# A change to a kernel

A Trainium2 kernel in raw Bass. Each change is traced through the code before it is run; then its result is given, and at the end why.

## The inputs

From the reference program:

~~~python
D_MODEL = 1024
BATCH = 1
SEQ = 256
DEPTH = 1
CHUNK = 64
ATT_HEADS = 8
HEAD_DIM = 64
ATT_WIDTH = ATT_HEADS * HEAD_DIM
LRU_WIDTH = D_MODEL - ATT_WIDTH
LRU_BLOCKS = 8
LRU_BLOCK_DIM = LRU_WIDTH // LRU_BLOCKS
CONV_WIDTH = 4
LRU_C = 8.0
Q_BLOCK = 128
N_GROUPS = 4
EXPERTS_PER_GROUP = 8
TOP_K_INNER = 2
D_EXPERT = 256
RMS_EPS = 1e-6
IN_SIZES = (ATT_WIDTH, ATT_WIDTH, ATT_WIDTH, ATT_HEADS, LRU_WIDTH, LRU_WIDTH)
IN_COLS = sum(IN_SIZES)
DEPTH_2 = 4
N_MIXERS = 3
D_FF = 2816
NORM_EPS = 1e-6
HALF_STEP = 0.5
ML_HEADS = 4
ML_DQK = D_MODEL // 8
ML_DV = D_MODEL // 4
ML_CHUNK = 64
ML_CONV = 4
ML_GATE_CAP = 15.0
ML_IN = 2 * ML_HEADS * ML_DQK + 2 * ML_HEADS * ML_DV + 2 * ML_HEADS
RW_HEAD = 64
RW_HEADS = D_MODEL // RW_HEAD
RW_LORA_W = 64
RW_LORA_A = 64
RW_LORA_G = 128
RW_LN_EPS = 64e-5
RT_HEADS = 4
RT_DK = D_MODEL // RT_HEADS
RT_DV = 2 * RT_DK
RT_CHUNK = 128
RT_ROPE_BASE = 10000.0
RT_IN = 2 * RT_HEADS * RT_DK + 2 * RT_HEADS * RT_DV
F32 = jnp.float32
def setup_inputs(seed=0):
    out = dict(first_inputs(seed))
    for name, value in second_inputs(seed + 1).items():
        if name != "x":
            out[name + "_2"] = value
    return out
def setup_inputs(seed=0):
    import zlib
    import numpy as np
    out = dict(_drawn_inputs(seed))
    spreads = {}
    factors = {'b_a': 8.0, 'b_x': 4.278, 'b_group': 2.821}
    for name, (base, spread) in spreads.items():
        noise = np.random.default_rng([zlib.crc32(name.encode()), seed]).standard_normal(out[name].shape)
        drawn = base * np.exp(spread * noise) if base else spread * noise
        out[name] = jnp.asarray(drawn.astype(out[name].dtype))
    for name, factor in factors.items():
        out[name] = (out[name] * factor).astype(out[name].dtype)
    return out
~~~

## The kernel

This version passes the check below. Parts that the changes do not touch are left out, as marked.

~~~python
from contextlib import ExitStack
import concourse.bass as bass
import numpy as np
from concourse import mybir
F32, F32R, I32 = mybir.dt.float32, mybir.dt.float32r, mybir.dt.int32
ACT, ALU = mybir.ActivationFunctionType, mybir.AluOpType
AX = mybir.AxisListType.X
P, T, D = 128, 256, 1024
KT, TT = D // P, T // P
RING, BANKS = 3, 4
PW = 256
EPS = 1e-6
# ... lines 13 to 16 left out
GROUPS, PER_GROUP = 4, 8
# ... lines 18 to 22 left out
RW_HEADS, RW_N, RW_CHUNK = 16, 64, 64
VEC = {}
# ... lines 25 to 28 left out
    VEC[_name] = (_at, _rows)
    _at += _rows
VEC_ROWS = _at
VEC_TILES = -(-VEC_ROWS // P)
# ... lines 33 to 40 left out
CON_COLS = _at
# ... lines 42 to 74 left out
class Counts:
# ... lines 76 to 81 left out
        self.lows = 0
# ... lines 83 to 90 left out
        self.end = "load"
        self.times = 1.0
        self.late = []
        self.home = 0
    @property
    def quarter(self):
        return 4 * self.x if self.end in ("plain", "norm") else 4 * (self.x - 1)
    def crossed(self):
        if self.end in ("plain", "norm"):
            self.x += 1
            self.sums += 1
        if self.end == "norm":
            self.adds += 1
            self.gain += 1
        self.x_stats += 1
        self.end = "ready"
    def norm(self, low=True):
        self.norms += 1
        self.lows += low
    def ends(self, kind, times=1.0, home=0):
        self.end, self.times, self.late, self.home = kind, times, [self.p - 2, self.p - 1], home
# ... lines 112 to 119 left out
def block_kernel(nc, d, out, consts, decays):
    ctx = ExitStack()
    with ctx:
        def sem(name):
            return ctx.enter_context(nc.semaphore(name))
# ... lines 125 to 131 left out
        X = sb("X", [P, TT, D])
        act_at = top[0]
        act_both = sb("act_both", [P, KT, 2 * T], F32R)
        act_hi, act_lo = act_both[:, :, 0:T], act_both[:, :, T:2 * T]
# ... lines 136 to 138 left out
        w_hi = sb("w_hi", [P, RING, KT * PW], F32R)
        w_lo = sb("w_lo", [P, RING, KT * PW], F32R)
        gain_offset = [top[0]]
        gain = sb("gain", [P, D])
        vecs = sb("vecs", [P, VEC_TILES * P])
        con = sb("con", [P, CON_COLS])
# ... lines 145 to 148 left out
        ssq = sb("ssq", [P, 8])
        msq = sb("msq", [P, 4])
        rstd = sb("rstd", [P, 4])
# ... lines 152 to 154 left out
        scratch = sb("scratch", [P, TT, D])
        silu_out = sb("silu_out", [P, 2, 2 * T])
        gated = sb("gated", [P, 2, 2 * T])
        diag = gated[:, 0, 0:TT * P].rearrange("p (t c) -> p t c", t=TT)
        work0 = top[0]
        assert work0 < nc.sbuf_usable_end
        def layout(prefix, *specs, at=None):
            a = work0 if at is None else at
            made = []
            for name, shape, *dt in specs:
                made.append(nc.alloc_sbuf_tensor_at(f"{prefix}_{name}", shape, dt[0] if dt else F32, offset=a))
# ... lines 166 to 169 left out
        def home_of(at):
            if at not in homes:
                homes[at] = [nc.alloc_sbuf_tensor_at(f"home_{part}{at}", [P, KT * PW], F32R, offset=work0 + at + j * KT * PW * 4)
                             for j, part in enumerate(("hi", "lo"))]
            return homes[at]
        bank = [ctx.enter_context(nc.psum_tensor(f"bank{i}", [P, 512], F32)) for i in range(BANKS)]
        acc = [ctx.enter_context(nc.psum_tensor(f"acc{i}", [P, 512], F32)) for i in range(BANKS)]
        raw_loaded = [sem(f"raw_loaded{i}") for i in range(RING)]
        hi_made = sem("hi_made")
        lo_made = sem("lo_made")
        tensor_done = sem("tensor_done")
        evacuated = [sem(f"evacuated{i}") for i in range(BANKS)]
        acc_done = sem("acc_done")
# ... lines 183 to 189 stand in the diff
        diag_ready = sem("diag_ready")
        turned = sem("turned")
        norm_hi = sem("norm_hi")
        normed = sem("normed")
        first_turned = sem("first_turned")
# ... lines 195 to 202 left out
        ident_loaded, consts_loaded = sem("ident_loaded"), sem("consts_loaded")
        cleared = sem("cleared")
        mix_loaded, mix_turned, mix_ready = sem("mix_loaded"), sem("mix_turned"), sem("mix_ready")
# ... lines 206 to 211 left out
        class Order:
            def __init__(self, eng, name):
                self.eng, self.sem, self.n = eng, order[name], 0
            def __call__(self, ins):
                self.n += 1
                ins.then_inc(self.sem, 1)
                self.eng.wait_ge(self.sem, self.n)
# ... lines 219 to 224 left out
        ident = C("ident")
        def sp_panel(sp, p, slot, views):
            if not isinstance(p, int) or p >= RING:
                sp.wait_ge(lo_made, p - (RING - 1))
# ... lines 229 to 236 left out
        def act_split(act, slot, loads, used, size=KT * PW, rows=P):
            act.wait_ge(raw_loaded[slot], 16 * loads)
            if used is not None:
                act.wait_ge(tensor_done, used)
            act.activation(w_hi[0:rows, slot, 0:size], raw[0:rows, slot, 0:size], ACT.Copy).then_inc(hi_made, 1)
        def dve_split(dve, p, slot, size=KT * PW, rows=P):
            dve.wait_ge(hi_made, p + 1)
            dve.tensor_tensor(w_lo[0:rows, slot, 0:size], raw[0:rows, slot, 0:size],
                              w_hi[0:rows, slot, 0:size].bitcast(F32), ALU.subtract).then_inc(lo_made, 1)
# ... lines 246 to 259 left out
        def wait_evacuated(eng, n):
            eng.wait_ge(evacuated[n % BANKS], n // BANKS + 1)
# ... lines 262 to 265 left out
        def pe_columns_T(pe, b, slot, hi=act_hi, lo=act_lo, wait=None):
# ... lines 267 to 285 left out
        def pe_columns_tok(pe, b, slot, hi=act_hi, lo=act_lo):
            for t in range(TT):
                for k in range(KT):
                    w, tok = slice(k * PW, k * PW + PW), slice(t * P, t * P + P)
# ... lines 290 to 292 left out
        def pe_narrow_half(pe, n, t, a, cols, wait=None):
            for k in range(KT):
                if wait:
                    wait(k)
                tok = slice(t * P, t * P + P)
# ... lines 298 to 306 left out
        def pe_rows(pe, slot, k0, start, hi=mix_hi, lo=mix_lo):
            for k in range(2):
                for t in range(TT):
                    for half in range(2):
                        w, tok = slice(k * D + half * 512, k * D + half * 512 + 512), slice(t * P, t * P + P)
# ... lines 312 to 314 left out
        def pe_last_rows(pe, panels, ready):
            for t in range(TT):
                tok = slice(t * P, t * P + P)
# ... lines 318 to 320 left out
                for k in range(2):
                    for half in range(2):
                        w = slice(k * D + half * 512, k * D + half * 512 + 512)
                        last = split_product(pe, acc[2 * t + half][:, :], hi[:, k0 + k, tok], lo[:, k0 + k, tok],
                                             w_hi[:, slot, w], w_lo[:, slot, w], False, False)
# ... lines 326 to 330 left out
                for half in range(2):
                    for k in range(2):
                        w = slice(k * D + half * 512, k * D + half * 512 + 512)
                        last = split_product(pe, acc[2 * t + half][:, :], hi[:, k0 + k, tok], lo[:, k0 + k, tok],
                                             w_hi[:, slot, w], w_lo[:, slot, w], False, k == 1)
                    last.then_inc(tensor_done if t == half == 1 else acc_done, 1)
        def pe_project(pe, c, panels, columns, first=0, **more):
            for j in range(first, panels):
                p, n = c.p + j, c.n + j
                pe.wait_ge(lo_made, p + 1)
# ... lines 341 to 351 stand in the diff
            def acc_sum(q):
                if q < 3:
                    act.wait_ge(acc_done, 3 * c.sums + q + 1)
                else:
                    act.wait_ge(tensor_done, c.e)
                if q >= 2:
                    act.wait_ge(acc_summed, 4 * c.adds + q - 1)
                act.activation(silu_out[:, q % 2, :], acc[q][:, :], ACT.Square,
                               scale=1.0 / (32.0 * c.times), accum_out=ssq[:, q:q + 1]).then_inc(acc_summed, 1)
            def x_sum(t):
                wait_x(act, c, t, 0)
                act.activation(scratch[:, t, 0:512], X[:, t, 0:512], ACT.Square, scale=1.0 / 32.0,
                               accum_out=ssq[:, 4 + 2 * t:5 + 2 * t]).then_inc(x_summed_act, 1)
            def spread(t):
                act.wait_ge(x_rstd, 2 * c.x_stats + t + 1)
                act.activation(diag[:, t, :], ident, ACT.Copy, scale=rstd[:, 2 + t:3 + t]).then_inc(diag_ready, 1)
            def high(t):
                for j in range(KT // 2):
                    act.wait_ge(turned, 8 * c.norms + 4 * t + j + 1)
                    for m in range(2):
                        k = 2 * j + m
                        last = act.activation(dst[:, k, t * P:t * P + P], turn_place(c, t, k), ACT.Copy,
                                              scale=vecs[:, g + k:g + k + 1])
                    last.then_inc(norm_hi, 1)
            def next_panel(i):
                for p in c.late[i:i + 1] if late else []:
                    if p + RING < TOTAL_PANELS:
                        act_split(act, (p + RING) % RING, loads(p + RING), c.e, *ODD.get(p + RING, ()))
            if norm:
                acc_sum(0)
                acc_sum(1)
            if home is not None:
                q = c.late[0] + RING
                act.wait_ge(raw_loaded[q % RING], 16 * loads(q))
# ... lines 386 to 394 stand in the diff
                spread(0)
            if norm:
                acc_sum(3)
            if c.end == "summed":
# ... lines 399 to 407 stand in the diff
                    next_panel(0)
# ... lines 409 to 424 stand in the diff
                    q, cols = 2 * t + half, slice(half * 512, half * 512 + 512)
                    dve.wait_ge(acc_summed, 4 * c.adds + q + 1)
                    dve.tensor_tensor(scratch[:, t, cols], acc[q][:, :], gain[:, cols], ALU.mult).then_inc(acc_scaled, 1)
            def add(t):
                if c.end == "norm":
                    dve.wait_ge(acc_rstd, 2 * c.adds + t + 1)
                    for half in range(2):
                        x, cols = X[:, t, half * 512:half * 512 + 512], slice(half * 512, half * 512 + 512)
                        dve.wait_ge(acc_scaled, 4 * c.adds + 2 * t + half + 1)
                        dve.scalar_tensor_tensor(x, scratch[:, t, cols], rstd[:, t:t + 1], x, ALU.mult,
                                                 ALU.add).then_inc(x_quarter, 1)
                elif c.end == "plain":
# ... lines 437 to 440 left out
                    for half in range(2):
                        x = X[:, t, half * 512:half * 512 + 512]
                        dve.tensor_tensor(x, x, acc[2 * t + half][:, :], ALU.add).then_inc(x_quarter, 1)
            def x_sum(t):
                if c.end != "summed":
                    wait_x(dve, c, t, 1)
                    dve_x_sum(dve, t)
            def lower(t):
                for j in range(KT // 2):
                    dve.wait_ge(norm_hi, 8 * c.norms + 4 * t + j + 1)
                    for m in range(2):
                        k, tok = 2 * j + m, slice(t * P, t * P + P)
                        last = dve.scalar_tensor_tensor(act_lo[:, k, tok], turn_place(c, t, k), vecs[:, g + k:g + k + 1],
                                                        act_hi[:, k, tok].bitcast(F32), ALU.mult, ALU.subtract)
                    last.then_inc(normed, 1)
            def next_panel(i):
                for p in c.late[i:i + 1] if late else []:
                    dve_ahead(dve, p)
            norm = c.end == "norm"
# ... lines 460 to 463 left out
            if norm and g is None:
                gained(1)
                add(1)
                c.crossed()
                return
            x_sum(0)
            if norm:
                gained(1)
                if g is not None and low:
                    lower(0)
# ... lines 474 to 481 stand in the diff
                    next_panel(0)
                else:
                    q = c.late[0] + RING
                    dve.wait_ge(hi_made, q + 1)
# ... lines 486 to 502 stand in the diff
                pool.tensor_tensor(rstd[:, out:out + 1], msq[:, out:out + 1], exponent[:, 0:1], ALU.pow).then_inc(ready, 1)
            for t in range(TT):
                if c.end == "norm":
                    pool.wait_ge(acc_summed, 4 * c.adds + 2 * t + 2)
                    rstd_of(2 * t, t, EPS / c.times ** 2, acc_rstd)
                    if not norm:
                        continue
                pool.wait_ge(x_summed_act, 2 * c.x_stats + t + 1)
                pool.wait_ge(x_summed_dve, 2 * c.x_stats + t + 1)
                rstd_of(4 + 2 * t, 2 + t, EPS, x_rstd)
            c.crossed()
# ... lines 514 to 519 stand in the diff
            pe.wait_ge(diag_ready, 2 * c.norms + t + 1)
            for k in range(KT):
                if k in (4, 6):
                    if t == 0:
                        pe_result_free(pe, c.n + k // 2)
                    elif low:
                        pe.wait_ge(normed, 8 * c.lows + k // 2 + 1)
                    else:
                        pe.wait_ge(norm_hi, 8 * c.norms + k // 2 + 1)
                last = pe.matmul(turn_place(c, t, k), X[:, t, k * P:k * P + P], diag[:, t, :], start=True, stop=True)
                if k % 2:
                    last.then_inc(turned, 1)
        def pe_cross(pe, c, low=True):
            for t in range(TT):
                pe_turn(pe, c, t, low)
            c.crossed()
            c.norm(low)
        def after_norm(pe, c, t):
            def wait(k):
                if k % 2 == 0:
                    pe.wait_ge(normed, 8 * (c.lows - 1) + 4 * t + k // 2 + 1)
            return wait
        def pe_half(pe, b, weights, t, wait=None):
            for k in range(KT):
                if wait:
                    wait(k)
                w, tok = slice(k * PW, k * PW + PW), slice(t * P, t * P + P)
                last = split_product(pe, bank[b][:, t * PW:t * PW + PW], act_hi[:, k, tok], act_lo[:, k, tok],
                                     weights[0][:, w], weights[1][:, w], k == 0, k == KT - 1)
            return last
        def pe_half_part(pe, b, weights, t, low):
            for k in range(KT):
                dst, w, tok = bank[b][:, t * PW:t * PW + PW], slice(k * PW, k * PW + PW), slice(t * P, t * P + P)
                if low:
                    pe.matmul(dst, act_hi[:, k, tok], weights[1][:, w], start=False, stop=k == KT - 1)
# ... lines 555 to 560 stand in the diff
            home = home if c.end == "norm" else None
            if home is not None:
                second = home_of(home)
            pe_turn(pe, c, 0)
            c.lows += 1
            pe_result_free(pe, n)
            pe.wait_ge(lo_made, p + 1)
            pe_half(pe, n % BANKS, first, 0, after_norm(pe, c, 0))
            if home is None:
                c.lows -= 1
                pe_turn(pe, c, 1)
                c.lows += 1
            pe_result_free(pe, n + 1)
            if home is None:
                pe.wait_ge(lo_made, p + 2)
                pe_half(pe, (n + 1) % BANKS, second, 0)
            else:
                pe.wait_ge(hi_made, p + 2)
                pe_half_part(pe, (n + 1) % BANKS, second, 0, False)
                c.lows -= 1
                pe_turn(pe, c, 1)
                c.lows += 1
                pe.wait_ge(lo_made, p + 2)
                pe_half_part(pe, (n + 1) % BANKS, second, 0, True)
            pe_half(pe, n % BANKS, first, 1, after_norm(pe, c, 1)).then_inc(tensor_done, 1)
            pe_half(pe, (n + 1) % BANKS, second, 1).then_inc(tensor_done, 1)
            c.lows -= 1
            c.crossed()
            c.norm()
        def pool_load_gain(pool, c, src):
            if c.gain:
                pool.wait_ge(x_quarter, 4 * c.x)
# ... lines 593 to 612 left out
        def pe_units(pe, c, units):
            p0, r0 = c.p, c.n
            def pair(p, off, u0, i, between=None):
                for j in range(2):
                    pe.wait_ge(lo_made, p + (j + 1))
# ... lines 618 to 630 left out
            def down(p, off, i2, u_mod, start):
                pe.wait_ge(lo_made, p + 1)
# ... lines 633 to 649 left out
            def ready(i):
                pe.wait_ge(lo_made, p0 + tail + i)
                pe.wait_ge(hidden_ready, c.hidden + units - 1 + i)
            pe_last_rows(pe, [((p0 + tail - 1 + i) % RING, mix_hi, mix_lo, 2 * ((units + i) % 2)) for i in range(2)], ready)
        def act_units(act, c, units):
            p0, r0, e0 = c.p, c.n, c.e
            def cross(u, h, j, i):
                for m in range(2):
                    r = r0 + 2 + 4 * (u - 1) + 2 * j + m
                    act.wait_ge(tensor_done, 10 * i + (e0 + 2 + 5 * (u - 1) + 2 * j + m + 1))
                    act.activation(scratch[:, h, (2 * j + m) * T:(2 * j + m + 1) * T], bank[r % BANKS][:, T:2 * T],
                                   ACT.Copy).then_inc(cross_copied, 1)
            def silu(u, h, i):
                act.wait_ge(gate_summed, 4 * i + (2 * c.silus + 2 * u))
                act.activation(silu_out[:, h, :], gated[:, h, :], ACT.Silu).then_inc(silu_ready, 1)
            def cast(u, h, i):
                act.wait_ge(product_made, 4 * i + (2 * c.silus + 2 * u))
                act.activation(mix_hi[:, 2 * h:2 * h + 2, :].rearrange("p a b -> p (a b)"), gated[:, h, :],
                               ACT.Copy).then_inc(hi_done, 1)
# ... lines 669 to 673 left out
            act.activation(silu_out[:, 0, :], bank[r0 % BANKS][:, :], ACT.Silu).then_inc(evacuated[r0 % BANKS], 1)
# ... lines 675 to 677 left out
            act.activation(mix_hi[:, 0:2, :].rearrange("p a b -> p (a b)"), acc[0][:, :], ACT.Copy).then_inc(hi_done, 1)
# ... lines 679 to 698 left out
        def dve_units(dve, c, units):
# ... lines 700 to 719 left out
            def low(h, u):
                dve.wait_ge(hi_done, u + (hi0 + 1))
                dve.tensor_tensor(mix_lo[:, 2 * h:2 * h + 2, :].rearrange("p a b -> p (a b)"), gated[:, h, :],
                                  mix_hi[:, 2 * h:2 * h + 2, :].rearrange("p a b -> p (a b)").bitcast(F32),
                                  ALU.subtract).then_inc(hidden_ready, 1)
# ... lines 725 to 731 left out
            dve.tensor_tensor(mix_lo[:, 0:2, :].rearrange("p a b -> p (a b)"), acc[0][:, :],
                              mix_hi[:, 0:2, :].rearrange("p a b -> p (a b)").bitcast(F32),
                              ALU.subtract).then_inc(hidden_ready, 1)
# ... lines 735 to 766 left out
        for name, (first, rows) in VEC.items():
# ... lines 768 to 788 left out
        (f_w,) = layout("setup_f", ("w", [P, KT, F_ROWS]), at=work0 + 8192)
        f_hi, f_lo = layout("setup_f2", ("hi", [P, KT, F_ROWS], F32R), ("lo", [P, KT, F_ROWS], F32R), at=work0 + 12288)
        f_loads = [(f_w[:, :, at:at + ATT_HEADS], d["w_in"][0].rearrange("(k p) c -> p k c", p=P)[:, :, 3 * ATT_W:3 * ATT_W + 8])
                   for at in (0, 64)]
        MIX_ROWS = VEC["mix_norm"][1]
# ... lines 794 to 813 stand in the diff
            def done(self, ins, key, rep=0):
                assert self.count == rep * self.size + self.at[key], (key, self.count)
                self.count += 1
                ins.then_inc(self.sem, 1)
            def wait(self, eng, key, rep=0):
                eng.wait_ge(self.sem, rep * self.size + self.at[key] + 1)
# ... lines 820 to 840 left out
        att_act = Steps("att_act", ["f_exp", "lam_exp", "f_ln", "lam_ln"] + [("gates", j) for j in range(4)]
                        + [("powers", j) for j in range(4)] + [("exp", h) for h in range(4)] + ["sqrt"]
                        + [("exp", 4), ("exp", 5), ("lru_high", 0), ("lru_high", 1), ("high", 0), ("high", 1), ("exp", 6),
                           ("exp", 7), ("high", 2), ("high", 3)])
# ... lines 845 to 852 left out
        def att_moved(c):
            c.p += 14; c.n += len(A_RES); c.e += len(A_EV) + 2
            c.ends("plain")
            c.late = []
        def sp_att(sp, c):
            w = d["w_in"][0].rearrange("(k p) c -> p k c", p=P)
# ... lines 859 to 865 stand in the diff
                    for dst, src in f_loads:
                        sp.dma_start(dst, src).then_inc(f_loaded, 16)
                sp_panel(sp, p, p % RING, [(col_view(p % RING), w[:, :, at:at + PW])])
            w = d["w_out"][0].rearrange("(j k p) c -> j p k c", p=P, k=2)
            for j, rows in enumerate(A_OUT):
                p = c.p + len(A_PANELS) + j
                sp_panel(sp, p, p % RING, [(row_view(p % RING), w[rows])])
        def pool_att(pool, c):
# ... lines 874 to 878 left out
            for first in (0, 64):
                pool.dma_start(b_rows[first:first + ATT_HEADS, :],
                               d["b_forget"][0].rearrange("(h a) -> h a", a=1)).then_inc(b_loaded, 16)
            pool.wait_ge(consts_loaded, 16)
            pool.wait_ge(x_rstd, 2)
            for odd, key in enumerate(("even", "odd")):
                rows = slice(0, ATT_HEADS) if odd else slice(64, 64 + ATT_HEADS)
                pick = ident[rows, (0 if odd else 64) + odd:(0 if odd else 64) + ATT_HEADS:2]
# ... lines 887 to 895 left out
            for odd, key in enumerate(("c_even", "c_odd")):
                rows = slice(0, ATT_HEADS) if odd else slice(64, 64 + ATT_HEADS)
                att_pool.done(pool.tensor_copy(kz[rows, odd::2, :], f_c[rows, :].unsqueeze(1).to_broadcast([ATT_HEADS, 4, T])),
                              key)
# ... lines 900 to 906 stand in the diff
                last = pe.transpose(acc[0][:, j * P:j * P + P], rows_in[:, j, :], ident)
            last.then_inc(vec_turned, 1)
            def result(*key):
                pe_result_free(pe, N[key])
                return bank[N[key] % BANKS]
            def done(last):
                last.then_inc(tensor_done, 1)
            def project(x, j):
                p = c.p + A_PAN[x, j]
                pe.wait_ge(lo_made, p + 1)
# ... lines 917 to 946 left out
            def out_rows(j):
                p = c.p + len(A_PANELS) + j
                pe.wait_ge(lo_made, p + 1)
# ... lines 950 to 992 left out
            def ready(i):
                pe.wait_ge(lo_made, c.p + 13 + i)
                for pair in (2 * i, 2 * i + 1):
                    wait_evacuated(pe, N["values", pair])
# ... lines 997 to 1008 stand in the diff
                return bank[N[key] % BANKS]
            def read(last, *key):
                last.then_inc(evacuated[N[key] % BANKS], 1)
            def copy(dst, src, **more):
                return act.activation(dst, src, ACT.Copy, **more)
            def projected(x, j):
                pair = got(x, j)[:, :].rearrange("p (m t) -> p m t", m=2)
                if x in "qk":
                    for h in range(2):
                        rows, heads = slice(64 * h, 64 * h + 64), slice(4 * j + h, 4 * j + 4, 2)
                        last = copy((qz if x == "q" else kz)[rows, heads, :], pair[rows], scale=0.125 if x == "q" else 1.0)
                elif x == "v":
                    last = copy(v_tok[:, :, j * PW:j * PW + PW], pair)
                elif x == "gate":
# ... lines 1023 to 1051 left out
            def high(pair):
                att_act.done(copy(mix_hi[:, pair, :], got("values", pair)[:, 0:T]), ("high", pair))
# ... lines 1054 to 1057 left out
            act.activation(f_hi[:, :, :], f_w[:, :, :], ACT.Copy).then_inc(f_high, 1)
# ... lines 1059 to 1066 left out
            act.wait_ge(consts_loaded, 16)
# ... lines 1068 to 1081 left out
            act.activation(narrow_hi[:, :, :], narrow[:, :, :], ACT.Copy).then_inc(narrow_high, 1)
# ... lines 1083 to 1105 left out
            high(0)
            high(1)
# ... lines 1108 to 1112 left out
            high(2)
            act_split(act, (c.p + 13) % RING, loads(c.p + 13), E["out", 0])
            turned_copy(6)
            turned_copy(7)
            high(3)
# ... lines 1118 to 1130 stand in the diff
            def ahead(x, j):
                q = c.p + A_PAN[x, j] + RING
                dve_split(dve, q, q % RING)
            def conv(pair):
                wait_evacuated(dve, N["rec", pair])
# ... lines 1136 to 1165 left out
            def low(pair):
                att_act.wait(dve, ("high", pair))
# ... lines 1168 to 1171 left out
            dve.tensor_tensor(f_lo[:, :, :], f_w[:, :, :], f_hi[:, :, :].bitcast(F32), ALU.subtract).then_inc(f_low, 1)
            dve.wait_ge(vec_turned, 1)
            dve.tensor_copy(vecs[:, MIX_ROWS:], acc[0][:, MIX_ROWS:VEC_TILES * P]).then_inc(vec_ready, 1)
# ... lines 1175 to 1199 left out
            dve.tensor_tensor(narrow_lo[:, :, :], narrow[:, :, :], narrow_hi[:, :, :].bitcast(F32),
                              ALU.subtract).then_inc(narrow_low, 1)
# ... lines 1202 to 1307 left out
        def sp_moe(sp, c):
# ... lines 1309 to 1311 left out
            sp.wait_ge(lo_made, MOE_PANEL)
            sp.wait_ge(order_known, 1)
            first = [sp.value_load(g_id[0:1, r:r + 1], min_val=0, max_val=GROUPS - 1) * PER_GROUP for r in range(GROUPS)]
            for (kind, u), p in MOE_PAN.items():
                at = (p - MOE_PANEL) % RAW_RING
                if p >= MOE_PANEL + RAW_RING:
                    sp.wait_ge(lo_made, p - (RAW_RING - 1))
# ... lines 1319 to 1321 left out
        def pe_moe(pe, c):
# ... lines 1323 to 1365 left out
            for j in range(4):
                b = result("share", j)
                for h in range(2):
                    e = 2 * j + h
                    for t in range(TT):
                        last = pe.matmul(b[:, h * T + t * P:h * T + t * P + P], combine[:, t, e:e + 1].to_broadcast([P, P]),
                                         ident, start=True, stop=True)
# ... lines 1373 to 1379 left out
            def columns(kind, u):
                p = MOE_PAN[kind, u]
                slot = p % RING
                pe.wait_ge(lo_made, p + 1)
# ... lines 1384 to 1397 left out
            def half_rows(u, half):
                p, e, r = MOE_PAN["D", u], u % PER_GROUP, u // PER_GROUP
                slot = p % RING
                if half == 0:
                    pe.wait_ge(lo_made, p + 1)
# ... lines 1403 to 1410 left out
            def rows(u):
                p = MOE_PAN["D", u]
                pe.wait_ge(lo_made, p + 1)
# ... lines 1414 to 1456 left out
        def act_moe(act, c):
# ... lines 1458 to 1464 left out
            def split(p, used):
# ... lines 1466 to 1471 left out
                act.activation(w_hi[:, p % RING, :], moe_slab(p), ACT.Copy).then_inc(hi_made, 1)
            def ahead(kind, u):
                split(MOE_PAN[kind, u] + RING, E[kind, u])
            def gather(r, half):
                b = got("gather", r, half)
                for j in range(4):
                    k = 4 * half + j
                    last = act.activation(moe_xhi[:, r - 1, k * P:k * P + P], b[:, j * P:j * P + P], ACT.Copy,
                                          scale=vecs[:, g + k:g + k + 1])
# ... lines 1481 to 1486 left out
            for i, ranks in enumerate(((0, 2), (2, 3))):
                b = got("back", i)
                act.activation(moe_back[:, ranks[0]:ranks[1], :].rearrange("p a t -> p (a t)"),
                               b[:, 0:(ranks[1] - ranks[0]) * T], ACT.Copy).then_inc(evacuated[N["back", i] % BANKS], 1)
            split(MOE_PANEL, c.e)
            for j in range(4):
                b = got("share", j)
                act.activation(share[:, 2 * j:2 * j + 2, :].rearrange("p a t -> p (a t)"), b[:, :],
                               ACT.Copy).then_inc(evacuated[N["share", j] % BANKS], 1)
            split(MOE_PANEL + 1, c.e)
            split(MOE_PANEL + 2, c.e)
            def hidden_hi(u):
                h = u % 2
                if u < DENSE:
                    wait_evacuated(act, N["U", u])
                    act.activation(mix_hi[:, 2 * h:2 * h + 2, :].rearrange("p a b -> p (a b)"), gated[:, h, :],
                                   ACT.Copy).then_inc(hi_done, 1)
                else:
                    got("T", u)
                    act.activation(mix_hi[:, 2 * h:2 * h + 2, 0:P], part[h][:, 0:2 * P].rearrange("p (a b) -> p a b", a=2),
                                   ACT.Copy).then_inc(hi_done, 1)
            def outputs(u):
                r = u // PER_GROUP - 1
                for half, kind in enumerate(("D0", "D")):
                    got(kind, u)
                    act.activation(moe_xhi[:, r, half * 512:half * 512 + 512], outs[half][:, :],
                                   ACT.Copy).then_inc(out_hi, 1)
# ... lines 1514 to 1523 left out
            for u in range(DENSE, EXPERTS):
# ... lines 1525 to 1528 left out
                act.activation(silu_out[:, u % 2, 0:PW], part[u % 2][:, 0:PW], ACT.Silu).then_inc(silu_made, 1)
# ... lines 1530 to 1539 left out
        def dve_moe(dve, c):
# ... lines 1541 to 1560 left out
            def split(p):
# ... lines 1562 to 1564 left out
                dve.wait_ge(hi_made, p + 1)
                dve.tensor_tensor(w_lo[:, p % RING, :], moe_slab(p), w_hi[:, p % RING, :].bitcast(F32),
                                  ALU.subtract).then_inc(lo_made, 1)
# ... lines 1568 to 1596 left out
            dve.tensor_tensor(e_all[:, :, :], inner[:, :, :], over(small[:, 2, :], TT, 8),
                              ALU.subtract).then_inc(router, 1)
# ... lines 1599 to 1655 left out
            def product(u):
# ... lines 1657 to 1665 left out
                else:
                    r, e = u // PER_GROUP - 1, u % PER_GROUP
                    dve.wait_ge(silu_made, u - DENSE + 1)
                    dve.scalar_tensor_tensor(gated[:, h, 0:PW], silu_out[:, h, 0:PW], weight[:, r, e:e + 1],
                                             part[h][:, PW:2 * PW], ALU.mult, ALU.mult).then_inc(product_ready, 1)
            def hidden_lo(u):
                h = u % 2
                dve.wait_ge(hi_done, hi0 + u + 1)
                if u < DENSE:
                    dve.tensor_tensor(mix_lo[:, 2 * h:2 * h + 2, :].rearrange("p a b -> p (a b)"), gated[:, h, :],
                                      mix_hi[:, 2 * h:2 * h + 2, :].rearrange("p a b -> p (a b)").bitcast(F32),
                                      ALU.subtract).then_inc(hidden_ready, 1)
                else:
                    dve.tensor_tensor(mix_lo[:, 2 * h:2 * h + 2, 0:P], part[h][:, 0:2 * P].rearrange("p (a b) -> p a b", a=2),
                                      mix_hi[:, 2 * h:2 * h + 2, 0:P].bitcast(F32), ALU.subtract).then_inc(hidden_ready, 1)
            def outputs(u):
                r = u // PER_GROUP - 1
                for half in range(2):
                    cols = slice(half * 512, half * 512 + 512)
                    dve.wait_ge(out_hi, 2 * r + half + 1)
                    dve.tensor_tensor(moe_xlo[:, r, cols], outs[half][:, :], moe_xhi[:, r, cols].bitcast(F32),
                                      ALU.subtract).then_inc(out_lo, 1)
# ... lines 1688 to 1731 left out
        def dve_final(dve, c):
            dve_cross(dve, c)
            dve.wait_ge(gain_loaded, 16 * (c.gain + 1))
            for t in range(TT):
                dve.wait_ge(x_rstd, 2 * (c.x_stats - 1) + t + 1)
                for half in range(2):
                    cols = slice(half * 512, half * 512 + 512)
                    dve.scalar_tensor_tensor(X[:, t, cols], X[:, t, cols], rstd[:, 2 + t:3 + t], gain[:, cols],
                                             ALU.mult, ALU.mult).then_inc(x_quarter, 1)
                dve.wait_ge(x_quarter, 4 * c.x + 2 * t + 2)
# ... lines 1742 to 1773 left out
        def pe_out_panels(pe, c, panels, ready, src):
            for j in range(panels - 2):
                pe.wait_ge(lo_made, c.p + j + 1)
# ... lines 1777 to 1903 left out
        def act_ml(act, c, r):
# ... lines 1905 to 1961 left out
            for h in range(4):
                b = got("num", h)
                for t in range(TT):
                    last = act.activation(ml_qk[:, 2 * h + t, :], b[:, t * T:t * T + T], ACT.Square,
                                          scale=ml_rd[:, t, h:h + 1], accum_out=ml_ss[:, t, h:h + 1])
                ml_act.done(last, f"squares{h}", r)
            ml_pool.wait(act, "rs", r)
            for h in range(2):
                for t in range(TT):
                    last = act.activation(scratch[:, t, h * ML_DV:(h + 1) * ML_DV], acc[h][:, t * T:t * T + T], ACT.Copy,
                                          scale=ml_rs[:, t, h:h + 1])
                ml_act.done(last, f"scaled{h}", r)
            projected("o", 2)
            def high(j):
                ml_dve.wait(act, f"out{j}", r)
                ml_act.done(act.activation(mix_hi[:, 2 * j:2 * j + 2, :], ml_o[:, 2 * j:2 * j + 2, :], ACT.Copy), f"high{j}", r)
# ... lines 1978 to 2217 left out
        def act_rt(act, c):
# ... lines 2219 to 2233 left out
            def squares(h):
                for t in range(TT):
                    act.wait_ge(tensor_done, E["y", h, t])
                    last = act.activation(silu_out[:, 0, :], rt_y(h, t)[:, :], ACT.Square,
                                          accum_out=rt_ss[:, 2 * h + t:2 * h + t + 1])
# ... lines 2239 to 2242 left out
            def high(h):
                rt_dve.wait(act, f"mixed{h}")
                for i in range(2):
                    hi, lo, k = rt_out(4 * h + 2 * i)
                    act.activation(hi[:, k:k + 2, :], rt_g[:, 4 * h + 2 * i:4 * h + 2 * i + 2, :],
                                   ACT.Copy).then_inc(hi_done, 1)
# ... lines 2249 to 2323 left out
                dve.wait_ge(tensor_done, E["S", h])
# ... lines 2325 to 2403 left out
        L, CHUNKS = RW_CHUNK, T // RW_CHUNK
# ... lines 2405 to 2422 left out
        RW_PAN = {"k": 0, "l1": 4, "l2": 5, "r": 6, "v": 10, "out": 14}
# ... lines 2424 to 2495 left out
        def pe_rw(pe, c):
# ... lines 2497 to 2503 left out
            def mix_ready(x):
# ... lines 2505 to 2572 left out
            for ch in range(CHUNKS):
                tok = slice(ch * L, ch * L + L)
# ... lines 2575 to 2660 left out
            def out_rows(j, t, halves=(0, 1)):
                p, tok = c.p + RW_PAN["out"] + j, slice(t * P, t * P + P)
# ... lines 2663 to 2688 left out
        def act_rw(act, c):
            late, p0 = c.late, c.p
# ... lines 2691 to 2698 left out
            def high(x, quarters=range(4)):
                i = RW_MIXES.index(x)
                if i >= 2 and 0 in quarters:
                    act.wait_ge(tensor_done, E[{"a": ("k", 3), "g": ("l1", "w"), "r": ("l1", "a"), "v": ("l1", "g")}[x]])
                for q in quarters:
                    act.wait_ge(rw_mixed, 4 * i + q + 1)
                    act.activation(rw_set(x)[0][:, 2 * q:2 * q + 2, :], rw_mix(x)[:, 2 * q:2 * q + 2, :],
                                   ACT.Copy).then_inc(rw_mhi, 1)
# ... lines 2707 to 2727 left out
            def second(x, dst, v):
# ... lines 2729 to 2851 left out
        def dve_rw(dve, c):
# ... lines 2853 to 2984 left out
            for ch in range(CHUNKS):
# ... lines 2986 to 2994 left out
                tok = slice(ch * L, ch * L + L)
# ... lines 2996 to 3014 left out
                    read(dve.tensor_tensor(yt, yt, x[:, :], ALU.add), "X", ch, l)
                    rw_dve.done(dve.tensor_tensor(eight(z), eight(acc[ch][:, :]), mask(f"level{l + 1}"), ALU.mult),
                                ("link", ch, l + 1))
            def spread(a, n):
                return a.unsqueeze(2).to_broadcast([P, n, RW_N])
# ... lines 3020 to 3035 left out
            def scale(*part):
# ... lines 3037 to 3039 left out
                rw_dve.done(dve.tensor_tensor(y, y, spread(rw_var[:, part[0], k0:k1], k1 - k0), ALU.mult), ("scale", *part))
            def out(*part):
                k0, k1 = rw_cols(part)
                ch = part[0]
                tok = slice(ch * L, ch * L + L)
# ... lines 3045 to 3055 left out
            def state(ch, half):
                cols = slice(256 * half, 256 * half + 256)
                new, old = rw_S[:, (ch + 1) % 2, cols], rw_S[:, ch % 2, cols]
                end = rw_end[:, 4 * half:4 * half + 4, ch:ch + 1].to_broadcast([P, 4, RW_N])
                dve.wait_ge(tensor_done, E["S", ch, half])
# ... lines 3061 to 3110 left out
            rw_pool.done(pool.tensor_tensor(norm, norm, exponent[:, 0:32], ALU.pow), "norm")
# ... lines 3112 to 3128 left out
                    rw_pool.done(pool.tensor_tensor(v, v, exponent[:, 0:k1 - k0], ALU.pow), ("rstd", *part))
# ... lines 3130 to 3140 left out
        at = 0
# ... lines 3142 to 3148 left out
        def _(sp):
# ... lines 3150 to 3160 left out
        def _(pool):
# ... lines 3162 to 3171 left out
        def _(act):
# ... lines 3173 to 3182 left out
        def _(dve):
# ... lines 3184 to 3193 left out
        def _(pe):
# ... lines 3195 to 3222 left out
~~~

## The check

Each version is built for the chip and then run in the instruction-level simulator with its race detector on. The run must end, and the outputs must be finite and agree with the reference within bounds. A version can fail by a data race, a semaphore race, a deadlock, NaN or inf, wrong values, a read of memory that it has not written, or a refusal by the build. The simulator fills memory that was never written with NaN and refuses most reads of bytes that still belong to an earlier tile. The race detector takes semaphore waits and drains, with what follows from them, as order. Queue order serves between TensorE's matmuls and transposes, except in the row-tile case below; on another engine it does not order a compute instruction's write after an earlier compute instruction's read, whatever the distance. It also counts as data races, when nothing orders them, two engines on one PSUM bank and 32-partition quadrant, reads included; two matmuls from different row tiles of one tiling mode into one bank and quadrant; and two Pool instructions in which different Q7 cores both read or both write the same 16 partitions, the cores being counted from each operand's start partition. A wait on an engine's compute instruction covers its earlier compute instructions. Most reads of SBUF or PSUM bytes last written under another tensor's name are refused, padding included.

## Change 1, to the kernel above

~~~diff
--- before.py
+++ after.py
@@ -183,7 +183,8 @@
         acc_scaled = sem("acc_scaled")
         acc_summed = sem("acc_summed")
         acc_rstd = sem("acc_rstd")
-        x_loaded = sem("x_loaded")
+        x_loaded = [sem(f"x_loaded{t}") for t in range(TT)]
+        warmer_ready = sem("warmer_ready")
         x_quarter = sem("x_quarter")
         x_summed_act, x_summed_dve = sem("x_summed_act"), sem("x_summed_dve")
         x_rstd = sem("x_rstd")
@@ -341,11 +342,8 @@
                 pe_result_free(pe, n)
                 columns(pe, n % BANKS, p % RING, **(more if j == 0 else {})).then_inc(tensor_done, 1)
         def wait_x(eng, c, t, half):
-            if c.end == "load":
-                eng.wait_ge(x_loaded, 16)
-            else:
-                eng.wait_ge(x_quarter, c.quarter + 2 * t + half + 1)
-        def act_cross(act, c, g=None, dst=act_hi, low=True, late=True, between=None, home=None):
+            eng.wait_ge(x_quarter, c.quarter + 2 * t + half + 1)
+        def act_cross(act, c, g=None, dst=act_hi, low=True, late=True, home=None):
             norm = c.end == "norm"
             home = home if norm else None
             last = norm and g is None
@@ -386,9 +384,6 @@
                 act.activation(home_of(home)[0][:, :], raw[:, q % RING, :], ACT.Copy).then_inc(hi_made, 1)
             if not last:
                 x_sum(0)
-            if between:
-                x_sum(1)
-                between(0)
             if norm:
                 acc_sum(2)
             if g is not None:
@@ -399,9 +394,7 @@
                 x_sum(1)
             if g is not None:
                 high(0)
-            if between:
-                between(1)
-            elif not last and c.end != "summed":
+            if not last and c.end != "summed":
                 x_sum(1)
             if g is not None:
                 if home is None:
@@ -409,16 +402,39 @@
                 spread(1)
                 high(1)
                 next_panel(1)
-                if between:
-                    between(2)
                 c.late = []
             c.crossed()
             if g is not None:
                 c.norm(low)
+        def act_load(act, c, g):
+            def spread(t):
+                act.wait_ge(x_rstd, t + 1)
+                act.activation(diag[:, t, :], ident, ACT.Copy, scale=rstd[:, 2 + t:3 + t]).then_inc(diag_ready, 1)
+            def high(t):
+                for j in range(KT // 2):
+                    act.wait_ge(turned, 4 * t + j + 1)
+                    for k in (2 * j, 2 * j + 1):
+                        last = act.activation(act_hi[:, k, t * P:t * P + P], turn_place(c, t, k), ACT.Copy,
+                                              scale=vecs[:, g + k:g + k + 1])
+                    last.then_inc(norm_hi, 1)
+            act.wait_ge(x_loaded[0], 16)
+            act.activation(scratch[:, 0, 0:512], X[:, 0, 0:512], ACT.Square, scale=1.0 / 32.0,
+                           accum_out=ssq[:, 4:5]).then_inc(x_summed_act, 1)
+            act.wait_ge(ident_loaded, 16)
+            act.wait_ge(mix_ready, 1)
+            spread(0)
+            act_split(act, 0, 1, None)
+            spread(1)
+            high(0)
+            act_split(act, 1, 1, None)
+            high(1)
+            act_split(act, 2, 1, None)
+            c.crossed()
+            c.norm()
         def dve_x_sum(dve, t):
             dve.scalar_tensor_tensor(scratch[:, t, 512:D], X[:, t, 512:D], 1.0 / D, X[:, t, 512:D], ALU.mult, ALU.mult,
                                      accum_out=ssq[:, 5 + 2 * t:6 + 2 * t]).then_inc(x_summed_dve, 1)
-        def dve_cross(dve, c, g=None, low=True, late=True, between=None, home=None):
+        def dve_cross(dve, c, g=None, low=True, late=True, home=None):
             home = home if c.end == "norm" else None
             def gained(t):
                 for half in range(2):
@@ -474,8 +490,6 @@
             add(1)
             x_sum(1)
             if g is not None:
-                if between:
-                    between(0)
                 if low and not norm:
                     lower(0)
                 if home is None:
@@ -486,17 +500,39 @@
                     dve.wait_ge(x_rstd, 2 * c.x_stats + 2)
                     dve.tensor_tensor(home_of(home)[1][:, :], raw[:, q % RING, :], home_of(home)[0][:, :].bitcast(F32),
                                       ALU.subtract).then_inc(lo_made, 1)
-                if between:
-                    between(1)
                 if low:
                     lower(1)
                 next_panel(1)
-                if between:
-                    between(2)
                 c.late = []
             c.crossed()
             if g is not None:
                 c.norm(low)
+        def dve_load(dve, c, g):
+            def lower(t):
+                for j in range(KT // 2):
+                    dve.wait_ge(norm_hi, 4 * t + j + 1)
+                    for k in (2 * j, 2 * j + 1):
+                        tok = slice(t * P, t * P + P)
+                        last = dve.scalar_tensor_tensor(act_lo[:, k, tok], turn_place(c, t, k), vecs[:, g + k:g + k + 1],
+                                                        act_hi[:, k, tok].bitcast(F32), ALU.mult, ALU.subtract)
+                    last.then_inc(normed, 1)
+            dve.wait_ge(mix_turned, 1)
+            dve.tensor_copy(vecs[:, 0:MIX_ROWS], acc[3][:, 0:MIX_ROWS]).then_inc(mix_ready, 1)
+            dve.wait_ge(x_loaded[0], 16)
+            dve_x_sum(dve, 0)
+            dve.wait_ge(x_loaded[1], 16)
+            dve_x_sum(dve, 1)
+            dve.wait_ge(x_summed_act, 1)
+            dve.scalar_tensor_tensor(scratch[:, 1, 0:512], X[:, 1, 0:512], 1.0 / D, X[:, 1, 0:512], ALU.mult, ALU.mult,
+                                     accum_out=ssq[:, 6:7]).then_inc(x_summed_act, 1)
+            dve.wait_ge(mix_ready, 1)
+            dve_split(dve, 0, 0)
+            lower(0)
+            lower(1)
+            dve_split(dve, 1, 1)
+            dve_split(dve, 2, 2)
+            c.crossed()
+            c.norm()
         def pool_cross(pool, c, norm=True, low=True):
             def rstd_of(a, out, eps, ready):
                 own_pool(pool.tensor_scalar(msq[:, out:out + 1], ssq[:, a:a + 1], ssq[:, a + 1:a + 2], eps, ALU.add, ALU.add))
@@ -514,6 +550,8 @@
             if norm:
                 c.norm(low)
         def turn_place(c, t, k):
+            if c.end == "load":
+                return acc[2 * t + k // 4][:, k % 4 * P:k % 4 * P + P]
             b = acc[2 * t + k // 2] if k < 4 else bank[(c.n + k // 2) % BANKS]
             return b[:, k % 2 * P:k % 2 * P + P]
         def pe_turn(pe, c, t, low=True):
@@ -555,6 +593,34 @@
                 else:
                     pe.matmul(dst, act_hi[:, k, tok], weights[0][:, w], start=k == 0, stop=False)
                     pe.matmul(dst, act_lo[:, k, tok], weights[0][:, w], start=False, stop=False)
+        def pe_load(pe, c):
+            p, n = c.p, c.n
+            first, second = ((w_hi[:, q % RING, :], w_lo[:, q % RING, :]) for q in (p, p + 1))
+            for t in range(TT):
+                pe.wait_ge(diag_ready, t + 1)
+                for k in range(KT):
+                    last = pe.matmul(turn_place(c, t, k), X[:, t, k * P:k * P + P], diag[:, t, :], start=True, stop=True)
+                    if k % 2:
+                        last.then_inc(turned, 1)
+            dst = bank[n % BANKS][:, 0:PW]
+            for k in range(KT):
+                pe.wait_ge(hi_made, p + 1)
+                pe.wait_ge(norm_hi, k // 2 + 1)
+                pe.matmul(dst, act_hi[:, k, 0:P], first[0][:, k * PW:k * PW + PW], start=k == 0, stop=False)
+            pe.wait_ge(lo_made, p + 1)
+            for k in range(KT):
+                pe.matmul(dst, act_hi[:, k, 0:P], first[1][:, k * PW:k * PW + PW], start=False, stop=False)
+            for k in range(KT):
+                pe.wait_ge(normed, k // 2 + 1)
+                pe.matmul(dst, act_lo[:, k, 0:P], first[0][:, k * PW:k * PW + PW], start=False, stop=k == KT - 1)
+            c.lows += 1
+            pe_half(pe, n % BANKS, first, 1, after_norm(pe, c, 1)).then_inc(tensor_done, 1)
+            pe.wait_ge(lo_made, p + 2)
+            pe_half(pe, (n + 1) % BANKS, second, 0)
+            pe_half(pe, (n + 1) % BANKS, second, 1).then_inc(tensor_done, 1)
+            c.lows -= 1
+            c.crossed()
+            c.norm()
         def pe_cross_halves(pe, c, home=None):
             p, n = c.p, c.n
             first, second = ((w_hi[:, q % RING, :], w_lo[:, q % RING, :]) for q in (p, p + 1))
@@ -794,20 +860,27 @@
         def act_setup(act):
             act.dma_start(con[:, 0:P], consts[:, 0:P]).then_inc(ident_loaded, 16)
             act.dma_start(*vec_loads[0]).then_inc(mix_loaded, 16)
-            act.dma_start(X[:, :, :], d["x"][0].rearrange("(t p) c -> p t c", p=P)).then_inc(x_loaded, 16)
-            act.dma_start(con[:, P:], consts[:, P:]).then_inc(consts_loaded, 16)
+            for t in range(TT):
+                act.dma_start(X[:, t, :], d["x"][0, t * P:t * P + P, :]).then_inc(x_loaded[t], 16)
             act.wait_ge(cleared, 1)
             act.activation(silu_out[:, 0, 0:32], exponent[:, :], ACT.Square)
         def dve_setup(dve):
             dve.memset(exponent[:, :], -0.5).then_inc(cleared, 1)
+            dve.memset(gated[:, 1, :], 0.0).then_inc(warmer_ready, 1)
             dve.memset(rows_in[:, VEC_TILES - 1, :], 0.0).then_inc(cleared, 1)
             dve.memset(f_w[:, :, :], 0.0).then_inc(cleared, 1)
         def pe_setup(pe):
+            def warmer(n):
+                for _ in range(n):
+                    pe.matmul(acc[2][:, :], gated[:, 1, 0:P], gated[:, 1, :], start=True, stop=True)
+            pe.wait_ge(warmer_ready, 1)
+            warmer(2)
             pe.wait_ge(ident_loaded, 16)
             pe.wait_ge(mix_loaded, 16)
             pe.matmul(acc[3][:, 0:MIX_ROWS], rows_in[0:MIX_ROWS, 0, :], ident[0:MIX_ROWS, 0:MIX_ROWS], start=True,
                       stop=True).then_inc(mix_turned, 1)
             pe.wait_ge(mix_ready, 1)
+            warmer(3)
         class Steps:
             def __init__(self, name, steps):
                 self.sem, self.at, self.size, self.count = sem(name), {k: i for i, k in enumerate(steps)}, len(steps), 0
@@ -859,7 +932,10 @@
             for j, (part, half) in enumerate(A_PANELS):
                 p = c.p + j
                 at = IN_A[part] + half * PW
+                if j == 1:
+                    sp.wait_ge(x_loaded[0], 16)
                 if j == RING:
+                    sp.dma_start(con[:, P:], consts[:, P:]).then_inc(consts_loaded, 16)
                     sp.wait_ge(cleared, 3)
                     for dst, src in vec_loads[1:]:
                         sp.dma_start(dst, src).then_inc(vec_loaded, 16)
@@ -900,7 +976,7 @@
                 att_pool.wait(pool, key)
             att_moved(c)
         def pe_att(pe, c):
-            pe_cross_halves(pe, c)
+            pe_load(pe, c)
             N, E = att_places(c)
             pe.wait_ge(vec_loaded, 16 * len(vec_loads[1:]))
             for j in range(VEC_TILES):
@@ -997,12 +1073,7 @@
             pe_last_rows(pe, [((c.p + 12 + i) % RING, mix_hi, mix_lo, 2 * i) for i in range(2)], ready)
             att_moved(c)
         def act_att(act, c):
-            def first_split(p):
-                act_split(act, p, 1, None)
-                if p == 0:
-                    act.wait_ge(ident_loaded, 16)
-                    act.wait_ge(mix_ready, 1)
-            act_cross(act, c, VEC["mix_norm"][0], between=first_split)
+            act_load(act, c, VEC["mix_norm"][0])
             N, E = att_places(c)
             def got(*key):
                 act.wait_ge(tensor_done, E[key])
@@ -1118,13 +1189,7 @@
             att_moved(c)
         def dve_att(dve, c):
             own = own_dve
-            def first_split(p):
-                if p == 0:
-                    dve.wait_ge(mix_turned, 1)
-                    dve.tensor_copy(vecs[:, 0:MIX_ROWS], acc[3][:, 0:MIX_ROWS]).then_inc(mix_ready, 1)
-                    dve.wait_ge(mix_ready, 1)
-                dve_split(dve, p, p)
-            dve_cross(dve, c, VEC["mix_norm"][0], between=first_split)
+            dve_load(dve, c, VEC["mix_norm"][0])
             N, E = att_places(c)
             def read(last, *key):
                 last.then_inc(evacuated[N[key] % BANKS], 1)
~~~

### Trace

1. Hunks in order.
- `x_loaded` becomes two semaphores, and `warmer_ready` is new.
- `wait_x` loses its load branch. `act_cross` and `dve_cross` lose `between`.
- `act_load` and `dve_load` are new. They touch, among others, X, scratch, ssq, diag, act_hi, act_lo, vecs, w_hi and w_lo, and the semaphores x_summed_act, x_summed_dve, diag_ready, norm_hi, normed, hi_made and lo_made.
- `turn_place` gets a load branch that uses acc[0..3] only, four 128-column blocks to a bank.
- `pe_load` is new: turns, then panels 0 and 1 into bank[0] and bank[1].
- In setup X is loaded in two DMAs, a memset of gated[:, 1] is added, warmer matmuls go to acc[2], and the consts DMA moves to SP at j == 3.
- `pe_att`, `act_att` and `dve_att` call the new functions.

2. X loads. ACT reads only X[:, 0, 0:512], after `act.wait_ge(x_loaded[0], 16)`. DVE reads token tile 0 after x_loaded[0] and tile 1 after x_loaded[1]. PE reads X[:, 1] after diag_ready 2. That comes from spread(1) after x_rstd 2, which Pool gives after x_summed_dve 2, and DVE gave that after its wait on x_loaded[1]. The chain reaches both tiles, so the loads are ordered.

3. Can x_summed_act be met by different increments, now that ACT and DVE both raise it? ACT gives the first. DVE gives the second after `dve.wait_ge(x_summed_act, 1)`, so value 1 always means ACT and value 2 always means DVE. Pool reads ssq 4 and 5 at counts 1 and 1, and ssq 6 and 7 at counts 2 and 2. ACT's next increment, in a later crossing, lies after x_rstd 2, which Pool made after seeing 2. No ambiguity.

4. Warmer. The memset of gated[:, 1, :] precedes warmer_ready 1, and PE waits for it. diag lies in gated[:, 0, 0:256], so it is disjoint. The operands are SBUF fp32, 128 stationary columns and 512 moving, one bank of output. acc[2] has no reader during setup. The t = 1 turns write it later from the same engine, with start=True, and PE program order covers two TensorE writes from one row tile. acc[3] is read by DVE for vecs, and PE writes it again only after `pe.wait_ge(mix_ready, 1)`.

5. Deadlock, tried by hand.
- DVE: mix_turned, copy to vecs, sums for t = 0 and 1, then x_summed_act 1 from ACT, which needs x_loaded[0].
- Pool gives x_rstd 1 and 2. ACT does spread(0), split 0 (hi_made 1), spread(1), then high(0).
- PE gets diag_ready 1, makes turned 1..4, gets diag_ready 2, makes turned 5..8. It has no wait inside those loops.
- ACT high(0) gives norm_hi 1..4, split 1 gives hi_made 2, high(1) gives norm_hi 5..8, split 2 gives hi_made 3.
- DVE split 0 needs hi_made 1, lower(0) and lower(1) need norm_hi up to 8, and splits 1 and 2 need hi_made 2 and 3.
- PE uses norm_hi up to 4, lo_made 1, normed 1..4, then after_norm for t = 1 with lows - 1 = 0, so normed 5..8, then lo_made 2.
- SP waits for x_loaded[0] at j = 1, an ACT queue DMA issued independently. At j = 3 it waits for cleared 3, given by the three DVE memsets that carry it.
Every wait has a giver ahead of it.

6. PSUM banks of the turns. Before, for k < 4 the place was `acc[2 * t + k // 2]`, and k = 4..7 took bank[(c.n + k // 2) % BANKS]. So each pair j had a bank to itself, and the semaphores per pair (turned, norm_hi) separated engines by bank. Now the line is `acc[2 * t + k // 4][:, k % 4 * P:k % 4 * P + P]`. For t = 0, k = 0, 1, 2, 3 are columns 0, 128, 256 and 384 of acc[0], and k = 4..7 the same in acc[1]. Pairs 0 and 1 thus share one bank, while turned is still raised after every second k.

7. Do PE and ACT meet on acc[0]? PE: k = 0, k = 1 with turned 1, then k = 2 and k = 3 with turned 2, with no wait between. ACT high(0), j = 0: `act.wait_ge(turned, 4 * t + j + 1)` is turned 1, then it reads acc[0] columns 0..255. Nothing ties PE's k = 2 and 3 to before that read. ACT's earlier steps, spread(1) on x_rstd 2 and act_split on raw_loaded, do not depend on PE. Nor does PE wait for norm_hi before k = 2. So a write and a read of acc[0], all four quadrants, are unordered. In time PE may well be done, since ACT does a 2048-column split first, but the order is one of time and not of a semaphore. The Trainium skill's PSUM page says such accesses must be guarded by bank and quadrant, not by address.

8. Do ACT and DVE meet? DVE lower(0), j = 0: `dve.wait_ge(norm_hi, 4 * t + j + 1)` is norm_hi 1, then it reads acc[0] for k = 0 and 1 through turn_place. ACT goes at once to j = 1, needs turned 2, and reads acc[0] for k = 2 and 3. No semaphore orders the two reads. The check counts two engines on one bank and quadrant even when both read. At t = 1 the same holds: ACT at j = 0 reads acc[2] on turned 5 while PE may be at k = 2 and 3 there, and DVE's lower(1) j = 0 on norm_hi 5 faces ACT's j = 1 in acc[2]. The same pairing recurs in acc[1] and acc[3] with j = 2 and 3. DVE's `dve_split(dve, 0, 0)` before lower(0) waits only on hi_made 1, which ACT gave before high(0), so it does not hide the gap.

9. Correction to a possible escape: could DVE at t = 1 always lag ACT? ACT runs two activations per pair and DVE two operations per pair, one pair behind, so they overlap steadily. ACT's j = 1 follows right after norm_hi 1, exactly when DVE would start if split 0 were over. In lower(1) nothing else holds DVE back, so real overlap is likely too.

10. The rest. pe_load omits pe_result_free, but with c.n = 0 bank[0] and bank[1] are fresh, and the printed setup does not use them. The first matmul has k == 0 start and the others accumulate in columns 0:256. Then pe_half for t = 1 starts in columns 256:512, after t = 0 is complete. The transposes into acc for vec rows come after pe_load, and acc[0] had its last DVE read before normed 4, which PE waited for. The consts DMA writes con[:, P:], whose readers on Pool and ACT wait on consts_loaded 16, while those on PE and DVE are ordered through later semaphores of Pool and ACT. The values stay the same sums: scale 1/32 squared equals 1/D.

11. Weighing. Loads, counts, values and progress hold up. The packed turns put PE writes, ACT reads and DVE reads in one bank with only per-pair semaphores, and this is unordered on every schedule. The forecast is a data race, first on acc[0] between PE's k = 2 or 3 turn and ACT's j = 0 read, or between ACT and DVE reading.

Verdict before the run: it fails with a data race (chance of passing: 6 in 100).

### Result

The version failed with a data race.

~~~text
PsumBankConflict: PSUM bank conflict (core 0): Activation READ(acc0) and the earlier PE WRITE(acc0) both use PSUM bank 4, partitions 0-31, and nothing orders them: the earlier instruction is PE instruction #10 and engine Activation is only synchronized with PE instructions through #8.
Prior Instruction I-8776 :  PE Matmult out=[dt.float32@acc0_set+384:[[512, 128], [1, 128]]] in=[dt.float32@gated_68_set:[[1024, 128], [1, 128]], dt.float32@X_49_set+384:[[2048, 128], [1, 128]]] start_tensor_calc=True stop_tensor_calc=True tile_size=(128, 128) tile_position=(0, 0)  update:S[turned]++1
Current Instruction I-1935 : ACT Activation wait:S[turned]>=1 out=[dt.float32r@act_both_50_set:[[4096, 128], [1, 128]]] in=[dt.float32@acc0_set:[[512, 128], [1, 128]], 0, dt.float32@vecs_57_set:[[512, 128], [1, 1]], 0] func=ActivationFunctionType.Copy 
~~~

## Trying a fix

Steps 7 and 8 found this fault. PE #10, at `acc0_set+384`, is the k = 3 turn; the Activation read of columns 0 to 127 waits only for `turned` 1, given by #8, k = 1. ACT must await both pairs of a bank, and likewise DVE on `norm_hi`.

~~~diff
--- before.py
+++ after.py
@@ -413,5 +413,5 @@
             def high(t):
                 for j in range(KT // 2):
-                    act.wait_ge(turned, 4 * t + j + 1)
+                    act.wait_ge(turned, 4 * t + j // 2 * 2 + 2)
                     for k in (2 * j, 2 * j + 1):
                         last = act.activation(act_hi[:, k, t * P:t * P + P], turn_place(c, t, k), ACT.Copy,
@@ -511,5 +511,5 @@
             def lower(t):
                 for j in range(KT // 2):
-                    dve.wait_ge(norm_hi, 4 * t + j + 1)
+                    dve.wait_ge(norm_hi, 4 * t + j // 2 * 2 + 2)
                     for k in (2 * j, 2 * j + 1):
                         tok = slice(t * P, t * P + P)
~~~

The waits become 2, 2, 4, 4 and 6, 6, 8, 8, so each bank passes whole from PE to ACT to DVE. Every semaphore still ends at 8, which later crossings expect. PE gives all eight `turned` without waiting for ACT, and ACT's `norm_hi` do not wait for DVE, so no cycle appears. The remaining risk is a second fault hidden by the first, in the moved loads, the warmer or left-out lines. Chance of passing: 88 in 100.

The patched version passed the check.

The pass confirms both waits together; neither was tested alone, nor the version on a chip. It cures the fault and keeps the packing, giving up the overlap between pairs of one bank. `turn_place` could separate pairs instead, but a bank used again for t = 1 would then need a PE wait like those in `pe_turn`. The forecast errs: `diag_ready` ends at 2, not 8; PE's turns wait for ACT's `diag_ready`; ACT's `norm_hi` follow `act.wait_ge(mix_ready, 1)`, which DVE gives. No cycle results.

## Why change 1 failed

The deciding rule is in the check, and the Trainium skill's PSUM page says the same: two engines on one bank and quadrant need an order, reads included, even at disjoint columns. Before the change each pair of a token tile had its own bank.

The hazard is real on a chip: overlap gives `PSUM_COLLISION` and mostly wrong read data. Whether either pair of accesses would overlap in time was not measured.

The trace in hindsight. Steps 6 to 8 decided it and hold in their finding: packed banks against increments per pair. One clause of step 7 is false: ACT's earlier steps "do not depend on PE". `x_rstd` 2 follows DVE sums issued after `dve.wait_ge(mix_turned, 1)`, and ACT also waits for `mix_ready`, so they reach PE's setup matmul. They reach none of the turns, and the finding stands. The message did not reach step 8's ACT and DVE reads; the patched version orders them with its `norm_hi` wait. It keeps the printed load, warmer and counting lines, so its pass supports steps 2 to 5 under the check.

To carry over. When a change packs more blocks into one PSUM bank, check that semaphores order each access, before or after, against every access by another engine to the same bank and quadrant, reads included, not only against those to its own columns.
